# A change to a kernel

A Trainium2 kernel in Tile. Each change is traced through the code before it is run; then its result is given, and at the end why.

## The inputs

From the reference program:

~~~python
D_MODEL = 1024
BATCH = 1
SEQ = 256
DEPTH = 1
N_META = 16
EPS = 1e-6
D_HY = 512
HY_GROUPS = 8
HY_SHORT = 3
HY_EMB = 33
HY_BANDS = (HY_EMB - 1) // 2
HY_FFN = 64
HY_TARGET = 1e-2
HY_DECAY_HI = 0.3
HY_DECAY_LO = 1.5
D_RG = 1024
RG_HEADS = 8
RG_HEAD_DIM = D_RG // RG_HEADS
RG_CONV = 4
RG_C = 8.0
PEER_HEADS = 8
N_KEYS = 128
N_EXPERTS = N_KEYS * N_KEYS
D_KEY = 256
D_HALF = D_KEY // 2
PEER_TOPK = 16
PEER_CHUNK = 16
D_IN = 3 * D_HY + 2 * D_RG + 2 * D_MODEL
DEPTH_2 = 2
N_A = DEPTH_2 // 2
N_B = DEPTH_2 - N_A
HEAD_DIM = 64
CHUNK = 128
N_SG = 12
SG_WIDTH = N_SG * HEAD_DIM
DIL_PAIRS = ((128, 1), (512, 4), (2048, 16))
HEADS_PER_DIL = 4
N_DIL_HEADS = HEADS_PER_DIL * len(DIL_PAIRS)
DIL_Q_WIDTH = N_DIL_HEADS * HEAD_DIM
DIL_OUT_WIDTH = HEADS_PER_DIL * HEAD_DIM
N_MEM = 256
MEM_HEADS = 4
MEM_WIDTH = MEM_HEADS * HEAD_DIM
N_EXPERTS_2 = 16
N_EXPERT_GROUPS = 4
EXPERTS_PER_GROUP = N_EXPERTS_2 // N_EXPERT_GROUPS
TOP_K = 2
D_EXPERT = 1024
MOE_BLOCK = 128
def setup_inputs(seed=0):
    out = dict(first_inputs(seed))
    for name, value in second_inputs(seed + 1).items():
        if name != "x":
            out[name + "_2"] = value
    return out
def setup_inputs(seed=0):
    import zlib
    import numpy as np
    out = dict(_drawn_inputs(seed))
    spreads = {}
    factors = {'rg_gate_b': 4.338, 'sg_ln_g_2': 8.0, 'sg_ln_b_2': 8.0, 'hy_freq': 2.734}
    for name, (base, spread) in spreads.items():
        noise = np.random.default_rng([zlib.crc32(name.encode()), seed]).standard_normal(out[name].shape)
        drawn = base * np.exp(spread * noise) if base else spread * noise
        out[name] = __import__('jax').numpy.asarray(drawn.astype(out[name].dtype))
    for name, factor in factors.items():
        out[name] = (out[name] * factor).astype(out[name].dtype)
    return out
~~~

## The kernel

This version passes the check below. Parts that the changes do not touch are left out, as marked.

~~~python
import math
from contextlib import ExitStack
import numpy as np
import concourse.bass as bass
import concourse.tile as tile
from concourse import mybir
F32 = mybir.dt.float32
F32R = mybir.dt.float32r
I32 = mybir.dt.int32
U32 = mybir.dt.uint32
AF = mybir.ActivationFunctionType
ALU = mybir.AluOpType
AX = mybir.AxisListType
PSUM = bass.MemoryType.PSUM
P = 128
D = 1024
T = 256
# ... lines 18 to 20 left out
EPS = 1e-6
# ... lines 22 to 26 left out
HL_A = 2
# ... lines 28 to 35 left out
SG = 768
NE = 16
# ... lines 38 to 40 left out
E = mybir.EngineType
ENGINES = {E.PE, E.Activation, E.DVE, E.Pool}
def tpool(tc, **kw):
    return tc.tile_pool(reuse_waits="tile", **kw)
# ... lines 45 to 85 left out
def prep(inp):
# ... lines 87 to 92 left out
    parts = [("g_mix", i["g_mix"]), ("b_gate", i["b_gate"]), ("hcw", i["hy_conv_w"]), ("hcb", i["hy_conv_b"]),
# ... lines 94 to 132 left out
    a["w_v"] = _chunks(i["w_v_shared_2"])
# ... lines 134 to 144 left out
class K:
    def __init__(self, tc, a, ctx):
        self.tc, self.nc, self.a = tc, tc.nc, a
# ... lines 148 to 154 stand in the diff
        nc.vector.memset(self.eps6, EPS)
        self.mhalf = self.cst.tile([P, 1], F32, name="mhalf")
# ... lines 157 to 159 left out
        self.xt = ctx.enter_context(tpool(tc, name="xt", bufs=1))
    def buffers(self, ctx, name, ring, hl):
        self.rings.append((ctx.enter_context(tpool(self.tc, name="ring" + name, bufs=ring)), ring))
# ... lines 163 to 169 stand in the diff
        self.le = c[:, 0:128]
        self.lt16 = c[:, 128:192].bitcast(mybir.dt.bfloat16)
# ... lines 172 to 184 left out
        self.st = [room[:, i].rearrange("p (a b) -> p a b", a=4) for i in range(2)]
# ... lines 186 to 190 left out
        self.ps = self.eps.enter_context(tpool(self.tc, name="ps", bufs=4, space=PSUM))
# ... lines 192 to 200 left out
    def load(self, ap, w=2048, parts=1):
        t = self.slot()
        v = t[:, :w] if parts == 1 else t.rearrange("p (k f) -> p k f", k=parts)
        self.nc.sync.dma_start(v, ap)
        return t
    def load_rows(self, *rows):
        t = self.slot()
        out = []
        for n, r in enumerate(rows):
            v = t[:, n * D:n * D + r.shape[0]]
            self.nc.sync.dma_start(v, bass.AP(tensor=r.tensor, offset=r.offset, ap=[[0, P], [1, r.shape[0]]]))
            out.append(v)
        return out
    def split(self, w, pieces=1, pool=None, share=0, lo=True):
        if pool is None:
            self.hturn += 1
            pool = self.next(self.hls, self.hturn - 1)
        hi = pool.tile([P, 2048], F32R, name="hi")
        rest, lo = lo, pool.tile([P, 2048], F32R, name="lo")
        n = 2048 // min(pieces, 2)
        for c in range(0, 2048, n):
            self.nc.scalar.activation(hi[:, c:c + n], w[:, c:c + n], AF.Copy)
        n = 2048 // pieces
        for c in range(0, 2048 if rest else 0, n):
            o = slice(c, c + n)
            self.rest(w[:, o], hi[:, o], lo[:, o], self.nc.gpsimd if c + n > 2048 - share else None)
        return hi, lo
# ... lines 228 to 242 stand in the diff
    def bank(self):
        return self.ps.tile([P, 512], F32, name="bank")
    def wide(self):
        return self.ps.tile([P, 1024], F32, name="wide", bufs=2)
    def rsqrt(self, pool, v, eps, scale=1.0, name="rstd", r=None):
        r = pool.tile([P, 1], F32, name=name) if r is None else r
        self.nc.gpsimd.tensor_scalar(r, v, scale, eps, op0=ALU.mult, op1=ALU.add)
        self.nc.gpsimd.tensor_tensor(out=r, in0=r, in1=self.mhalf, op=ALU.pow)
        return r
    def mm3(self, ps, lhs, rhs, start, stop):
        mm = self.nc.tensor.matmul
        mm(ps, lhs[0], rhs[0], start=start, stop=False)
        mm(ps, lhs[0], rhs[1], start=False, stop=False)
        mm(ps, lhs[1], rhs[0], start=False, stop=stop)
def mixing(k, X):
    tc, nc, a, ident = k.tc, k.nc, k.a, k.ident
    es = ExitStack()
    k.ps = es.enter_context(tpool(tc, name="ps", bufs=8, space=PSUM))
# ... lines 261 to 275 left out
    with tpool(tc, name="pf", bufs=1) as pf:
# ... lines 277 to 306 left out
        with tc.manual_schedule(engines=ENGINES):
            nc.vector.memset(h2[64:65, :], 1.0)
            nc.scalar.activation(h1[:, 0:1], k.ones[:64, 0:1], AF.Sin)
            p1 = k.bank()
# ... lines 311 to 382 left out
        ps = k.bank()
# ... lines 384 to 388 left out
        ps = proj(ct)
        nc.scalar.activation(out, ps, AF.Identity, bias=vec("hcb", ct), scale=vec("hcw", 12 + ct))
# ... lines 391 to 395 left out
        ps = proj(12 + ct)
# ... lines 397 to 407 left out
    pr = er.enter_context(tpool(tc, name="pr", bufs=2))
# ... lines 409 to 414 left out
        I = pr.tile([P, 4, L], F32, name="I")
# ... lines 416 to 479 left out
        ps = proj(20 + ct, NM)
        nc.scalar.activation(gel[:, ct, :], ps, AF.Gelu_apprx_tanh)
    for c in range(4):
        ps = k.bank()
# ... lines 484 to 506 left out
        ps = proj(28 + ct, NM)
# ... lines 508 to 517 left out
    for c2 in range(4):
        w = k.load_split(a["rg_out"][c2])
        for q in range(2):
# ... lines 521 to 527 left out
            nc.scalar.activation(mp[0][:, ct, :], sg[:, ct, :], AF.Copy)
            k.rest(sg[:, ct, :], mp[0][:, ct, :], mp[1][:, ct, :])
    ss = [k.cst.tile([P, 4], F32, name=f"ss{i}") for i in range(2)]
    for c2 in range(4):
        w = k.load_split(a["w_out"][c2])
        for i in range(2):
            ps = k.bank()
            for j in range(8):
                k.mm3(ps[:, :256], [x[:, j, i * P:(i + 1) * P] for x in mp], [x[:, j, :] for x in w], j == 0, j == 7)
            o = X[i][:, c2 * 256:(c2 + 1) * 256]
            nc.vector.tensor_add(o, o, ps[:, :256])
            nc.scalar.activation(sg[:, i * 4 + c2, :], o, AF.Square, accum_out=ss[i][:, c2:c2 + 1])
    es.close()
    return ss
def bcast_row(k, pool, ap, n, name, bufs=None):
# ... lines 543 to 550 stand in the diff
            for j in range(4):
                nc.tensor.transpose(ps[:, j * P:(j + 1) * P], src[i][:, (q * 4 + j) * P:(q * 4 + j + 1) * P], k.ident)
            p3 = ps.rearrange("p (j t) -> p j t", j=4)
# ... lines 554 to 560 stand in the diff
    BF = mybir.dt.bfloat16
    HK, HALF, NP = 8, 64, 64
    es = ExitStack()
    pp = es.enter_context(tpool(tc, name="pp", bufs=1))
    accp = es.enter_context(tpool(tc, name="acc", bufs=1, space=PSUM))
    k.ps = es.enter_context(tpool(tc, name="ps", bufs=4, space=PSUM))
    e1f, e2f, cs, gt = [[pp.tile([P, P], F32, name=f"{n}{i}") for i in range(2)] for n in ("e1f", "e2f", "cs", "gt")]
    xT = k.halves()
    with tpool(tc, name="pn", bufs=1, side="right") as pn:
        fill(pn)
        g_ffn = bcast_row(k, pn, a["g_ffn"], D, "g_ffn")
        xn = [pn.tile([P, D], F32, name=f"xn{i}") for i in range(2)]
# ... lines 573 to 583 left out
    acc = [[accp.tile([P, 512], F32, name=f"acc{i}{q}") for q in range(2)] for i in range(2)]
    def keys(w):
        ps = k.bank()
# ... lines 587 to 592 left out
    sm = es1.enter_context(tpool(tc, name="sm", bufs=2))
    kT = sm.tile([P, 16, P], F32, name="kT", bufs=1)
# ... lines 595 to 597 left out
    def query(h):
        w = k.load_split(a["wq"][h], 8, PC, SH0)
        qT = sm.tile([P, 2, T], F32, name="qT")
# ... lines 601 to 605 left out
        sc = []
        for i in range(2):
# ... lines 608 to 611 left out
            sc.append(sm.tile([P, 256], F32, name=f"sc{i}"))
# ... lines 613 to 618 left out
        V.match_replace(out=rep, in_to_replace=vals[:, 0:8], in_values=src, imm_value=-3.0e38)
# ... lines 620 to 630 left out
        V.tensor_tensor(out=cand, in0=tv[:, 0, :, None].to_broadcast([P, 16, 16]),
                        in1=tv[:, 1, None, :].to_broadcast([P, 16, 16]), op=ALU.add)
# ... lines 633 to 646 left out
    sc = {0: query(0)}
# ... lines 648 to 662 left out
        V.tensor_tensor(out=g3, in0=c3, in1=c3[:, :, 0:1].to_broadcast([P, HK, 16]), op=ALU.subtract)
        nc.scalar.activation(gt[i], gt[i], AF.Exp)
        V.tensor_reduce(out=l, in_=g3, axis=AX.X, op=ALU.add)
        V.reciprocal(l, l)
        V.tensor_tensor(out=g3, in0=g3, in1=l[:, :, None].to_broadcast([P, HK, 16]), op=ALU.mult)
    es1.close()
    po = es.enter_context(tpool(tc, name="po", bufs=2))
# ... lines 670 to 674 left out
    for src, dst in ((e1f, eT[0]), (e2f, eT[1]), (gt, gr)):
# ... lines 676 to 686 left out
        V.tensor_tensor(out=B, in0=irep, in1=eT[1][:, None, ts].to_broadcast([P, P, 8]), op=ALU.is_equal)
        Q = po.tile([P, HALF, 8], BF, name="Q")
        V.tensor_tensor(out=Q, in0=irep[:, b * HALF:(b + 1) * HALF], in1=eT[0][:, None, ts].to_broadcast([P, HALF, 8]),
                        op=ALU.is_equal)
# ... lines 691 to 693 left out
        ps = k.bank()
# ... lines 695 to 700 left out
        ps = gates(0, g)
        ts = slice(g * 8, g * 8 + 8)
        V.tensor_tensor(out=first[:, :2 * c, ts], in0=first[:, :2 * c, ts], in1=ps[:, :2 * c, :], op=ALU.mult)
# ... lines 704 to 715 left out
    def parts(src):
        hi = po.tile([P, 2, T], F32R, name="shi")
        lo = po.tile([P, 2, T], F32R, name="slo")
# ... lines 719 to 728 left out
    def values(c):
        return k.load_split(a["peer_v"][c * 256:(c + 1) * 256].rearrange("(m p) d -> p m d", p=P), 2)
# ... lines 731 to 738 left out
    for c in range(NP // 2 - 1):
        pn, wn = parts(first[:, 2 * c + 2:2 * c + 4]), values(c + 1)
        nc.scalar.activation(second[:, c], gates(1, c), AF.Copy)
        add(c, p, w)
        p, w = pn, wn
    c = NP // 2 - 1
    nc.scalar.activation(second[:, c], gates(1, c), AF.Copy)
    u = k.load_split(a["uT"][c + 1])
    for c in range(c, NP):
        if c + 1 < NP:
            ps = keys(u)
        if c + 2 < NP:
            u = k.load_split(a["uT"][c + 2])
        if c + 1 < NP:
            pn = weigh(ps, c + 1)
# ... lines 754 to 773 stand in the diff
    mv = [pool.tile([P, 2], F32, name=f"mv{i}") for i in range(2)]
    r = []
    for i in range(2):
        nc.vector.bn_aggr(mv[i], st[i])
        r.append(k.rsqrt(pool, mv[i][:, 1:2], LN_EPS, name=f"rstd{i}"))
    for i in range(2):
        for c in range(0, n, step):
            o = x[i][:, c:c + step]
            nc.vector.scalar_tensor_tensor(out=o, in0=o, scalar=mv[i][:, 0:1], in1=g_row[:, c:c + step],
                                           op0=ALU.subtract, op1=ALU.mult)
            nc.vector.scalar_tensor_tensor(out=out[i][:, c:c + step], in0=o, scalar=r[i], in1=b_row[:, c:c + step],
                                           op0=ALU.mult, op1=ALU.add)
def mem_kv(k, pool, layers):
    nc, a = k.nc, k.a
    memT = [x.rearrange("p (k c) -> p k c", k=8) for x in k.split(k.load(a["memT"]), pool=pool)]
    for layer, (mkT, mv) in enumerate(layers):
        w = k.load_split(a["wmk"][layer])
        for c in range(2):
            ps = k.bank()
            for j in range(8):
                k.mm3(ps[:, :256], [x[:, j, c * P:(c + 1) * P] for x in w], [x[:, j, :] for x in memT], j == 0, j == 7)
            nc.scalar.activation(mkT[:, c, :], ps[:, :256], AF.Copy)
        w = k.load_split(a["wmv"][layer])
        for c in range(2):
            ps = k.bank()
            for j in range(8):
                k.mm3(ps[:, :256], [x[:, j, c * P:(c + 1) * P] for x in memT], [x[:, j, :] for x in w], j == 0, j == 7)
            nc.scalar.activation(mv[:, c, :], ps[:, :256], AF.Copy)
class MemAttention:
# ... lines 803 to 809 stand in the diff
            c, o = h % 2, h // 2 * 64
            nc.tensor.matmul(ps[:, h, :], self.qmT[o:o + 64, c, i * P:(i + 1) * P], self.mkT[o:o + 64, c, :],
                             start=True, stop=True)
        m = pool.tile([P, 4], F32, name="mam", bufs=1)
        l = pool.tile([P, 4], F32, name="mal", bufs=1)
        nc.vector.tensor_reduce(out=m, in_=ps, axis=AX.X, op=ALU.max)
        nc.vector.tensor_scalar(m, m, -0.125, None, op0=ALU.mult)
        pr = pool.tile([P, 4, 256], F32, name="sc1")
# ... lines 818 to 829 stand in the diff
                nc.tensor.transpose(pt[:, h, m, :], pr[:, h, m * P:(m + 1) * P], k.ident)
# ... lines 831 to 836 stand in the diff
            for m in range(2):
                nc.tensor.matmul(po[o:o + 64, c * P:(c + 1) * P], self.mv[:, m, c * P + o:c * P + o + 64], pT[:, h, m, :],
                                 start=m == 0, stop=m == 1)
        po = po[:, :2 * P].rearrange("p (c t) -> p c t", c=2)
        o = (slice(None), slice(None), slice(i * P, (i + 1) * P))
        nc.scalar.activation(self.moT[0][o], po, AF.Copy)
        k.rest(po, self.moT[0][o], self.moT[1][o])
class Weights:
    def __init__(self, k, layer):
        self.k, self.layer = k, layer
        seq = []
        for e in range(NE + 1):
            for kind, ee, c in (("g", e, 0), ("u", e, 0), ("d", e - 1, 0), ("g", e, 1), ("d", e - 1, 1), ("u", e, 1)):
                if 0 <= ee < NE:
                    seq += [(kind, ee, c, r) for r in range(2)]
        late = [x for x in seq if x[0] == "d" and x[1] >= NE - 2]
        self.seq = [x for x in seq if x not in late] + late
        self.raw, self.parts, self.n = {}, {}, 0
    def load(self, n):
        while self.n <= min(n, len(self.seq) - 1):
            kind, e, c, r = self.seq[self.n]
            w = self.k.a[{"g": "w_gate", "u": "w_up", "d": "w_down"}[kind]]
            self.raw[self.n] = self.k.load(w[self.layer, e, r * 512:(r + 1) * 512, c * 512:(c + 1) * 512].rearrange(
                "(k p) f -> p k f", p=P), parts=4)
            self.n += 1
    def begin(self, n, pool=None):
        self.load(n)
        w = self.raw.pop(n)
        self.parts[n] = hi, lo = self.k.split(w, 2, pool, lo=False)
        def rest(eng=None, c0=0, c1=2048):
            self.k.rest(w[:, c0:c1], hi[:, c0:c1], lo[:, c0:c1], eng)
        return rest
    def prepare(self, n, pieces=1, share=0):
        if n < len(self.seq):
            self.load(n)
            self.parts[n] = self.k.split(self.raw.pop(n), pieces, share=share)
def router_rows(k, room, layer):
    nc = k.nc
    w2 = room[:, :256].rearrange("p (j s e) -> p j s e", j=8, s=2)
    for s in range(2):
        nc.gpsimd.tensor_tensor(out=w2[:, :, s], in0=k.wr, in1=k.gb[:, layer, :, s, None].to_broadcast([P, 8, NE]),
                                op=ALU.mult)
    both = room[:, 256:256 + 2 * NE]
    nc.vector.tensor_reduce(out=both, in_=w2.rearrange("p j s e -> p (s e) j"), axis=AX.X, op=ALU.add)
    ps = k.bank()[:, :2 * NE]
    nc.tensor.matmul(ps, k.ones, both, start=True, stop=True)
# ... lines 883 to 889 stand in the diff
    nb = n // P
    last = D // n - 1
    st = [pool.tile([P, D // 256, 6], F32, name=f"st{i}") for i in range(2)]
# ... lines 893 to 899 stand in the diff
    def add(ps, c, i):
        z = X[i][:, c * n:(c + 1) * n]
        V.scalar_tensor_tensor(out=z, in0=z, scalar=ALPHA, in1=ps[:, :n], op0=ALU.mult, op1=ALU.add)
        for q in range(n // 256):
            V.bn_stats(st[i][:, c * n // 256 + q, :], z[:, q * 256:(q + 1) * 256])
    def turn(c, *tiles):
        m = len(tiles)
        pt = k.wide() if m == 2 else k.bank()
        pt = pt[:, :nb * m * P].rearrange("p (j t) -> p j t", j=nb)
        for i in tiles:
            for q in range(nb):
                o = (i % m) * P
                nc.tensor.transpose(pt[:, q, o:o + P], X[i][:, c * n + q * P:c * n + (q + 1) * P], k.ident)
        j = c * nb
        nc.scalar.activation(zT[j // 4][:, j % 4:j % 4 + nb, tiles[0] * P:(tiles[-1] + 1) * P], pt, AF.Copy)
    def logits(i, c0, c1):
# ... lines 916 to 934 stand in the diff
                               op0=ALU.subtract, op1=ALU.mult)
    def second(i, c):
        o = X[i][:, c * 512:(c + 1) * 512]
        nc.scalar.activation(o, o, AF.Copy, scale=k.rstd[i])
# ... lines 939 to 941 left out
        V.scalar_tensor_tensor(out=o, in0=both[:, :NE], scalar=k.mv[i][:, 0:1], in1=raw[:, i], op0=ALU.mult, op1=ALU.subtract)
        V.scalar_tensor_tensor(out=o, in0=o, scalar=k.rstd[i], in1=both[:, NE:], op0=ALU.mult, op1=ALU.subtract)
# ... lines 944 to 953 stand in the diff
    product(pss[1], 1, w, slice(0, nk // 2))
    turn(last, 0)
    product(pss[1], 1, w, slice(nk // 2, nk))
    spread(0)
    first(0, 0)
    logits(0, 0, last)
    add(pss[1], last, 1)
    spread(1)
    turn(last, 1)
    logits(1, 0, last)
    logits(0, last, last + 1)
    logits(1, last, last + 1)
    for _ in range(3):
# ... lines 967 to 974 left out
    def rest():
        first(1, 1)
        return second(1, 1)
    return rest
def layer_a(k, X, xT, mkT, mv):
    tc, nc, a = k.tc, k.nc, k.a
    es = ExitStack()
    k.banks()
    p1 = es.enter_context(tpool(tc, name="la", bufs=1))
    sm = es.enter_context(tpool(tc, name="lasm", bufs=2))
    u = [p1.tile([P, SG], F32, name=f"u{i}") for i in range(2)]
    gv2 = p1.tile([P, 2, SG], F32, name="gv")
    gv = [gv2[:, i] for i in range(2)]
    st = [p1.tile([P, 3, 6], F32, name=f"gst{i}") for i in range(2)]
    qmT = p1.tile([P, 2, T], F32, name="qmT")
# ... lines 990 to 1003 stand in the diff
            for j in range(8):
                k.mm3(ps[:, :256], [x[:, j, i * P:(i + 1) * P] for x in xT], [x[:, j, :] for x in w], j == 0, j == 7)
            o = dst[i][:, q * 256:(q + 1) * 256]
# ... lines 1007 to 1026 stand in the diff
            nc.tensor.matmul(ps[:, g * P:(g + 1) * P], wT[:, q * 4 + g, :],
                             gv2[:, :, (q * 4 + g) * 64:(q * 4 + g + 1) * 64], start=True, stop=True)
        p4 = ps.rearrange("p (g i d) -> p g i d", g=4, i=2)
        for i in range(2):
            s = sm.tile([P, 4, 64], F32, name="s")
# ... lines 1032 to 1038 stand in the diff
            for j in range(2):
                nc.tensor.transpose(pt[:, (j * 2 + i) * P:(j * 2 + i + 1) * P],
                                    u[i][:, q * 256 + j * P:q * 256 + (j + 1) * P], k.ident)
        p3 = pt.rearrange("p (j t) -> p j t", j=2)
# ... lines 1043 to 1060 stand in the diff
    tc, nc, a = k.tc, k.nc, k.a
    es = ExitStack()
# ... lines 1063 to 1075 stand in the diff
    v = [p1.tile([P, SG], F32, name=f"v{i}") for i in range(2)]
    mixT = [p1.tile([P, 2, T], F32R, name=f"mixT{s}") for s in range(2)]
# ... lines 1078 to 1089 stand in the diff
        for g in range(3):
            slope = float(np.float32(2.0) ** np.float32(-8.0 * (g * 4 + hh + 1) / 12.0))
            nc.gpsimd.tensor_scalar(t[:, g, :], k.rel, -slope, None, op0=ALU.mult)
        nc.gpsimd.tensor_add(t, t, k.msk)
        bias[hh] = t
    def weights(hh):
        for i in range(2):
            nk = P * (i + 1)
            ps = k.wide().rearrange("p (g n) -> p g n", n=256)[:, :3, :nk]
            for g in range(3):
                c, o = (g * 4 + hh) // 2, (hh % 2) * 64
                nc.tensor.matmul(ps[:, g, :], qT[o:o + 64, c, i * P:(i + 1) * P], kT[o:o + 64, c, :nk],
                                 start=True, stop=True)
# ... lines 1103 to 1113 stand in the diff
    def turn(hh):
        pT[hh] = sm.tile([P, 9, P], F32, name="pT").rearrange("p (g m) t -> p g m t", g=3)
        for i in range(2):
            t = sc.pop((hh, i))
            pt = k.wide().rearrange("p (g n) -> p g n", n=256)[:, :3, :P * (i + 1)]
            for g in range(3):
                for m in range(i + 1):
                    nc.tensor.transpose(pt[:, g, m * P:(m + 1) * P], t[:, g, m * P:(m + 1) * P], k.ident)
            o = pT[hh][:, :, i:2 * i + 1, :].rearrange("p g m t -> p g (m t)")
            if i:
                nc.vector.tensor_copy(o, pt)
            else:
                nc.scalar.activation(o, pt, AF.Copy)
    def mix(hh):
        c, o = hh // 2, (hh % 2) * 64
        for i in range(2):
            n = 0
            for g in range(3):
                vc = (g * 4 + hh) * 64
                for m in range(i + 1):
                    nc.tensor.matmul(po[o:o + 64, c * T + i * P:c * T + (i + 1) * P], v[m][:, vc:vc + 64],
                                     pT[hh][:, g, i + m, :], start=n == 0, stop=n == 3 * (i + 1) - 1)
                    n += 1
# ... lines 1137 to 1167 stand in the diff
    turn(2)
    mix(1)
    turn(3)
# ... lines 1171 to 1177 stand in the diff
    nc = k.nc
    V = nc.vector
# ... lines 1180 to 1188 left out
    def bc(v, m):
        return v[:, :, None].to_broadcast([P, v.shape[1], m])
    def red(x, op):
        o = t(x.shape[1])
        V.tensor_reduce(out=o, in_=x, axis=AX.X, op=op)
# ... lines 1194 to 1196 left out
        V.tensor_tensor(out=o, in0=x, in1=y, op=op)
        return o
    def parts(i, c):
        x, hi, lo = (x[:, c * 512:(c + 1) * 512] for x in (X[i], *hp[i]))
# ... lines 1201 to 1203 left out
    pr, s = t(2, NE), t(2)
# ... lines 1205 to 1217 left out
    V.tensor_tensor(out=pr, in0=pr, in1=bc(s, NE), op=ALU.mult)
# ... lines 1219 to 1222 left out
        V.tensor_tensor(out=pairs[:, :, o:o + 4 - d], in0=s4[:, :, :4 - d], in1=s4[:, :, d:], op=ALU.add)
# ... lines 1224 to 1229 left out
    V.tensor_scalar(off, off, 1.0, 1e30, op0=ALU.subtract, op1=ALU.mult)
    sm = tt(s4, off.rearrange("p i g -> p (i g)")[:, :, None].to_broadcast([P, 8, 4]), ALU.add)
    sm = sm.rearrange("p (i g) c -> p i (g c)", i=2)
    top, rest = t(2, 8), t(2, NE)
# ... lines 1234 to 1237 left out
        V.match_replace(out=rest[:, i, :], in_to_replace=top[:, i, :], in_values=sm[:, i, :], imm_value=-3e38)
# ... lines 1239 to 1244 left out
    V.tensor_scalar(key, M, -1000.0, 1000.0, op0=ALU.mult, op1=ALU.add)
    V.tensor_tensor(out=key, in0=key, in1=pk[:, :2 * NE].rearrange("p (i e) -> p i e", i=2), op=ALU.add)
# ... lines 1247 to 1249 left out
    def finish():
        for f in late:
            f()
        V.tensor_reduce(out=most, in_=pn[:, :NE], axis=AX.X, op=ALU.max)
    def gates():
        pm = tt(pr, M, ALU.mult)
        s = red(pm, ALU.add)
        V.tensor_scalar(s, s, ALPHA, None, op0=ALU.mult)
# ... lines 1258 to 1264 stand in the diff
    gt = rt.tile([P, 2, NE], F32, name="gt")
    key = rt.tile([P, 2, NE], F32, name="key")
    most = rt.tile([P, 1], I32, name="most")
    st = k.st
# ... lines 1269 to 1288 stand in the diff
    def slots(e):
        for i in range(2):
            nc.gpsimd.tensor_scalar(Pm[i][e // 4][:, e % 4, :], k.iota, key[:, i, e:e + 1], None, op0=ALU.is_equal)
    xgp = es.enter_context(tpool(tc, name="xg", bufs=1))
    psm = es.enter_context(tpool(tc, name="psm", bufs=1, space=PSUM))
    def bank(n):
        return psm.tile([P, 512], F32, name=n)
    XG = [xgp.tile([P, 4, 8, 2, CAP], F32R, name="xg")]
    late = ExitStack()
# ... lines 1298 to 1301 left out
    def dispatch(q, j, name="pt"):
        ps = bank(name) if isinstance(name, str) else name
# ... lines 1304 to 1308 left out
        src = ps.rearrange("p (s e c) -> p e s c", s=2, e=4)
# ... lines 1310 to 1327 left out
    def multiply(n):
# ... lines 1329 to 1331 left out
        ps = psum[kind, e, c]
        hi, lo = parts.pop(n)
# ... lines 1334 to 1355 left out
    def turn(e):
        act = ACT.pop(e)
        pt = bank("pt")
        for j in range(8):
            nc.tensor.transpose(pt[:, j * 64:(j + 1) * 64], act[:, j * P:(j + 1) * P], k.ident[:64, :64])
        AT[e] = rows(e + 1)[:, 0] if e == NE - 1 else XG[2].tile([P, 8, 2, CAP], F32R, name="aT", bufs=1)
        p3 = pt.rearrange("p (j c) -> p j c", j=8)
        nc.scalar.activation(AT[e][:, :, 0, :], p3, AF.Copy)
        nc.vector.tensor_tensor(out=AT[e][:, :, 1, :], in0=p3, in1=AT[e][:, :, 0, :].bitcast(F32), op=ALU.subtract)
# ... lines 1365 to 1374 left out
        ps = psum.pop(("d", e, c))
# ... lines 1376 to 1383 left out
    def begin(i, c):
        nc.tensor.matmul(y[i][c], k.ident, X[i][:, c * 512:(c + 1) * 512], start=True, stop=False)
# ... lines 1386 to 1395 left out
    sm = es.enter_context(tpool(tc, name="msm", bufs=2))
# ... lines 1397 to 1400 left out
    for n, (kind, e, c, r) in enumerate(seq):
        multiply(n)
        if r:
# ... lines 1404 to 1416 left out
            else:
                later(n, down, e, c)
                later(n + 1 if n + 1 < len(seq) else n, combine, e, c)
        if e % 4 == 2 and e // 4 + 1 < NE // 4 and kind != "d":
            later(n, dispatch, e // 4 + 1, "gu".index(kind) * 2 + c * 4 + r)
        for f, args in todo.pop(n, []):
            f(*args)
        if n < 3:
            prepare(n + 4, 2 - n // 2)
        elif n == 3:
            early.close()
            pool = late.enter_context(tpool(tc, name="late", bufs=2, side="right"))
            XG += [pool.tile([P, XGB - 4, 8, 2, CAP], F32R, name="xg2", bufs=1), pool]
        else:
            m = n + 5 - len(seq)
            prepare(n + 3, *((1,), (2, 1024), (4, 1024))[max(m, 0)] if m < 3 else ())
# ... lines 1433 to 1444 stand in the diff
    es.close()
    overflow(k, layer, X, gt, key, most, y, stats)
    with tpool(tc, name="ln2", bufs=1) as sm, tpool(tc, name="tps", bufs=4, space=PSUM) as k.ps, \
            tc.manual_schedule(engines=ENGINES):
        nb = [sm.tile([P, 1], F32, name=f"nb{i}") for i in range(2)]
# ... lines 1450 to 1456 stand in the diff
    tc, nc, a = k.tc, k.nc, k.a
    n = nc.values_load(most[0:1, 0:1], min_val=0, max_val=T)
    with tc.If(n > OVC), ExitStack() as es:
        p1 = es.enter_context(tpool(tc, name="ov", bufs=1))
        k.ps = es.enter_context(tpool(tc, name="ovps", bufs=2, space=PSUM))
        xT = p1.tile([P, 8, T], F32, name="xT")
        transpose_rows(k, X, xT, None)
        gov = p1.tile([P, 2, NE], F32, name="gov")
        far = p1.tile([P, 2, NE], F32, name="far")
        nc.vector.scalar_tensor_tensor(out=gov, in0=key, scalar=float(OVC), in1=gt, op0=ALU.is_ge, op1=ALU.mult)
        nc.vector.tensor_scalar(far, key, 999.0, None, op0=ALU.is_lt)
        nc.vector.tensor_mul(gov, gov, far)
        act = [p1.tile([P, D], F32, name=f"act{i}") for i in range(2)]
        aT = p1.tile([P, 8, T], F32, name="aT")
        sg = p1.tile([P, 256], F32, name="sg")
        w = [p1.tile([P, 8, 256], F32, name=f"w{i}") for i in range(2)]
        with tc.For_i(0, NE, 1) as e:
            def quarter(name, c, dst):
                src = a[name][layer, bass.ds(e, 1), :, c * 256:(c + 1) * 256]
                nc.sync.dma_start(dst, src.rearrange("e (k p) f -> p (e k) f", p=P))
            def product(lhs, wt, i):
                ps = k.bank()[:, :256]
                for j in range(8):
                    nc.tensor.matmul(ps, lhs[:, j, i * P:(i + 1) * P], wt[:, j, :], start=j == 0, stop=j == 7)
                return ps
# ... lines 1482 to 1499 left out
def emit(tc, a, out):
    with ExitStack() as ctx:
        k = K(tc, a, ctx)
        nc = k.nc
        px = ctx.enter_context(tpool(tc, name="px", bufs=1))
        X = [px.tile([P, D], F32, name=f"X{i}") for i in range(2)]
        sums = mixing(k, X)
        pk = ctx.enter_context(tpool(tc, name="mkv", bufs=1))
        kv = [[pk.tile([P, 2, 256], F32, name=f"m{n}{i}") for n in "kv"] for i in range(2)]
        xT = []
# ... lines 1510 to 1516 stand in the diff
                V.tensor_scalar(nb[i], k.mv[i][:, 0:1], k.rstd[i], -1.0, op0=ALU.mult, op1=ALU.mult)
# ... lines 1518 to 1523 stand in the diff
                V.tensor_scalar(X[1][:, c * 512:(c + 1) * 512], y[1][c], k.mv[1][:, 0:1], k.rstd[1],
                                op0=ALU.subtract, op1=ALU.mult)
            for q in range(4):
# ... lines 1527 to 1535 left out
                o = (slice(None), slice(q * 2, q * 2 + 2))
                V.tensor_copy(hi[o], full)
# ... lines 1538 to 1545 left out
        def store(pool, y, nb, g, b):
# ... lines 1547 to 1561 left out
            second(0, 0)
            second(0, 1)
# ... lines 1564 to 1576 stand in the diff
    arrays = prep(inputs)
# ... lines 1578 to 1582 left out
    out = nc.dram_tensor("out", (T, D), F32, kind="ExternalOutput").ap()
# ... lines 1584 to 1586 left out
    return r.results[0]["out"].reshape(1, T, D)
~~~

## The check

Each version is built for the chip and then run in the instruction-level simulator with its race detector on. The run must end, and the outputs must be finite and agree with the reference within bounds. A version can fail by a data race, a semaphore race, a deadlock, NaN or inf, wrong values, a read of memory that it has not written, or a refusal by the build. The simulator fills memory that was never written with NaN and refuses most reads of bytes that still belong to an earlier tile. Tile gives a tile its slot at its first write; tiles of one tag take their slots in the order in which the code first writes them, while other ready work may be reordered; a deadlock over slots is found when the kernel is built.

## Change 1, to the kernel above

~~~diff
--- before.py
+++ after.py
@@ -148,7 +148,7 @@
         nc = self.nc
         self.cst = ctx.enter_context(tpool(tc, name="cst", bufs=1))
         self.rings, self.hls, self.turn, self.hturn = [], [], 0, 0
-        self.to_come, self.ready = [], []
+        self.queue, self.ready = [], []
         self.buffers(ctx, "a", RING_A, HL_A)
         self.ident = self.cst.tile([P, P], F32, name="ident")
         self.eps6 = self.cst.tile([P, 1], F32, name="eps6")
@@ -163,7 +163,9 @@
         self.hls.append((ctx.enter_context(tpool(self.tc, name="hl" + name, bufs=hl)), hl))
         self.turn = self.hturn = 0
     def grow(self, ctx):
+        n = self.hturn
         self.buffers(ctx, "b", RING_B, HL_B)
+        self.hturn = n % HL_A
         pool = ctx.enter_context(tpool(self.tc, name="pack", bufs=1))
         c = pool.tile([P, CST], F32, name="cpack")
         self.nc.scalar.dma_start(c, self.a["c_pack"])
@@ -228,15 +230,13 @@
     def rest(self, w, hi, lo, eng=None):
         (eng or self.nc.vector).tensor_tensor(out=lo, in0=w, in1=hi.bitcast(F32), op=ALU.subtract)
         return lo
-    def ahead(self, pieces=1, share=0, lo=True):
-        if not self.to_come:
-            return lambda: None
-        w = self.load(self.to_come.pop(0))
-        hi, lo = parts = self.split(w, pieces, share=share, lo=lo)
-        self.ready.append([x.rearrange("p (k c) -> p k c", k=8) for x in parts])
-        return lambda: self.rest(w, hi, lo, self.nc.gpsimd)
-    def take(self, ap, pieces=1):
-        return self.ready.pop(0) if self.ready else self.load_split(ap, pieces=pieces)
+    def chunk(self, ap, k=8, pieces=2, share=0):
+        return lambda: self.ready.append(self.load_split(ap, k, pieces, share))
+    def step(self, *args):
+        if self.queue:
+            self.queue.pop(0)(*args)
+    def take(self):
+        return self.ready.pop(0)
     def load_split(self, ap, k=8, pieces=1, share=0):
         hi, lo = self.split(self.load(ap, parts=k if len(ap.shape) > 2 else 1), pieces, share=share)
         return [x.rearrange("p (k c) -> p k c", k=k) for x in (hi, lo)]
@@ -543,8 +543,9 @@
     t = pool.tile([P, n], F32, name=name, **({"bufs": bufs} if bufs else {}))
     k.nc.scalar.dma_start(t, bass.AP(tensor=ap.tensor, offset=ap.offset, ap=[[0, P], [1, n]]))
     return t
-def transpose_rows(k, src, hi, lo, tiles=(0, 1)):
+def transpose_rows(k, src, hi, lo, tiles=(0, 1), now=True):
     nc = k.nc
+    rest = []
     for i in tiles:
         for q in range(2):
             ps = k.bank()
@@ -554,7 +555,10 @@
             o = (slice(None), slice(q * 4, q * 4 + 4), slice(i * P, (i + 1) * P))
             nc.scalar.activation(hi[o], p3, AF.Copy)
             if lo is not None:
-                k.rest(p3, hi[o], lo[o])
+                rest.append(lambda p3=p3, o=o: k.rest(p3, hi[o], lo[o]))
+                if now:
+                    rest.pop()()
+    return rest
 def peer(k, X, sums, fill, then):
     tc, nc, a = k.tc, k.nc, k.a
     V = nc.vector
@@ -754,20 +758,29 @@
         add(c, p, w)
         if c + 1 < NP:
             p, w = pn, values(c + 1)
+            if c + 2 == NP:
+                k.step()
     g_fin = bcast_row(k, po, a["g_final"], D, "g_fin", 1)
     half = [slice(c * 512, (c + 1) * 512) for c in range(2)]
-    for i in range(2):
-        ss = [pp.tile([P, 1], F32, name=f"fs{i}{c}") for c in range(2)]
-        for c, s in enumerate(half):
-            V.tensor_add(X[i][:, s], X[i][:, s], acc[i][c])
-            h = po.tile([P, 512], F32, name="h")
-            nc.scalar.activation(h, X[i][:, s], AF.Square, accum_out=ss[c])
-        nc.gpsimd.tensor_add(ss[0], ss[0], ss[1])
-        r = k.rsqrt(pp, ss[0], EPS, 1.0 / D, f"rf{i}")
-        for s in half:
-            V.scalar_tensor_tensor(out=X[i][:, s], in0=X[i][:, s], scalar=r, in1=g_fin[:, s],
-                                   op0=ALU.mult, op1=ALU.mult)
-        then(i)
+    with tc.manual_schedule(engines=ENGINES):
+        r = []
+        for i in range(2):
+            ss = [pp.tile([P, 1], F32, name=f"fs{i}{c}") for c in range(2)]
+            for c, s in enumerate(half):
+                V.tensor_add(X[i][:, s], X[i][:, s], acc[i][c])
+                h = po.tile([P, 512], F32, name="h")
+                nc.scalar.activation(h, X[i][:, s], AF.Square, accum_out=ss[c])
+            nc.gpsimd.tensor_add(ss[0], ss[0], ss[1])
+            r.append(k.rsqrt(pp, ss[0], EPS, 1.0 / D, f"rf{i}"))
+        rest = []
+        for i in range(2):
+            for s in half:
+                V.scalar_tensor_tensor(out=X[i][:, s], in0=X[i][:, s], scalar=r[i], in1=g_fin[:, s],
+                                       op0=ALU.mult, op1=ALU.mult)
+            rest += then(i)
+        for q in range(2):
+            for f in rest[q::2]:
+                f()
     es.close()
 def layer_norm_rows(k, pool, x, st, g_row, b_row, out, n=D, step=512):
     nc = k.nc
@@ -803,7 +816,7 @@
     def __init__(self, k, pool, qmT, mkT, mv, moT):
         self.k, self.pool, self.qmT, self.mkT, self.mv, self.moT = k, pool, qmT, mkT, mv, moT
         self.pr = {}
-    def weights(self, i):
+    def scores(self, i):
         k, nc, pool = self.k, self.k.nc, self.pool
         ps = k.wide().rearrange("p (h n) -> p h n", h=4)
         for h in range(4):
@@ -818,12 +831,14 @@
         for h in range(4):
             nc.scalar.activation(pr[:, h, :], ps[:, h, :], AF.Exp, bias=m[:, h:h + 1], scale=0.125,
                                  accum_out=l[:, h:h + 1])
-        nc.vector.reciprocal(l, l)
-        nc.gpsimd.tensor_tensor(out=pr, in0=pr, in1=l[:, :, None].to_broadcast([P, 4, 256]), op=ALU.mult)
-        self.pr[i] = pr
-    def mix(self, i):
+        self.pr[i] = pr, l
+    def norm(self, i):
+        pr, l = self.pr[i]
+        self.k.nc.vector.reciprocal(l, l)
+        self.k.nc.gpsimd.tensor_tensor(out=pr, in0=pr, in1=l[:, :, None].to_broadcast([P, 4, 256]), op=ALU.mult)
+    def turn(self, i):
         k, nc, pool = self.k, self.k.nc, self.pool
-        pr = self.pr.pop(i)
+        pr = self.pr[i][0]
         pt = k.wide().rearrange("p (h m t) -> p h m t", h=4, m=2)
         for h in range(4):
             for m in range(2):
@@ -831,6 +846,10 @@
         pT = pool.tile([P, 9, P], F32, name="pT")[:, :8].rearrange("p (h m) t -> p h m t", h=4)
         nc.scalar.activation(pT[:, 0:2], pt[:, 0:2], AF.Copy)
         nc.vector.tensor_copy(pT[:, 2:4], pt[:, 2:4])
+        self.pr[i] = pT
+    def mix(self, i):
+        k, nc = self.k, self.k.nc
+        pT = self.pr.pop(i)
         po = k.bank()
         for h in range(4):
             c, o = h % 2, h // 2 * 64
@@ -883,7 +902,7 @@
     both = room[:, 256 + 2 * NE:256 + 4 * NE]
     nc.scalar.activation(both, ps, AF.Copy)
     return w2, both
-def out_proj_ln(k, pool, sm, name, cat, nk, X, layer, router):
+def out_proj_ln(k, pool, sm, cat, nk, X, layer, router, hook=None):
     tc, nc, a = k.tc, k.nc, k.a
     V = nc.vector
     n = 2048 // nk
@@ -893,7 +912,7 @@
     zT = [sm.tile([P, 4, 256], F32, name="sc1") for i in range(2)]
     w2, both = router
     raw = k.wide().rearrange("p (i e) -> p i e", i=2)[:, :, :NE]
-    wt = k.moe = Weights(k, layer)
+    wt = k.moe
     def product(ps, i, w, part=slice(None)):
         for m, (j, parts) in list(enumerate(cat))[part]:
             k.mm3(ps[:, :n], [x[:, i * P:(i + 1) * P] for x in parts], [x[:, j, :] for x in w], m == 0, m == nk - 1)
@@ -916,19 +935,24 @@
         for j in range(c0 * nb, c1 * nb):
             nc.tensor.matmul(raw[:, i], zT[j // 4][:, j % 4, i * P:(i + 1) * P], w2[:, j, 0], start=j == 0, stop=j == 7)
     for c in range(last):
-        w = k.load_split(a[name][c], nk)
+        w = k.take()
         for i in range(2):
             ps = k.bank()
-            product(ps, i, w)
+            if c == i == 0 and hook:
+                product(ps, i, w, slice(0, 6))
+                hook()
+                product(ps, i, w, slice(6, nk))
+            else:
+                product(ps, i, w)
             add(ps, c, i)
+        k.step()
         if c:
             turn(c - 1, 0, 1)
-    w = k.load_split(a[name][last], nk)
+    w = k.take()
     g, b = k.load_rows(a["ln1_g"][layer], a["ln1_b"][layer])
     wt.load(8)
     warm = pool.tile([P, 1], F32, name="warm")
     nc.scalar.activation(warm, st[0][:, last - 1, 0:1], AF.Exp, scale=0.0)
-    wt.prepare(0, 2, 1024)
     def first(i, c):
         o = X[i][:, c * 512:(c + 1) * 512]
         V.scalar_tensor_tensor(out=o, in0=o, scalar=k.mv[i][:, 0:1], in1=g[:, c * 512:(c + 1) * 512],
@@ -944,10 +968,7 @@
     def spread(i):
         V.bn_aggr(k.mv[i], st[i])
         k.rsqrt(None, k.mv[i][:, 1:2], LN_EPS, r=k.rstd[i])
-    k.region = ExitStack()
-    k.region.enter_context(tc.manual_schedule(engines=ENGINES))
     pss = [k.bank() for i in range(2)]
-    wt.prepare(1, 2, 1024)
     product(pss[0], 0, w)
     turn(last - 1, 0, 1)
     add(pss[0], last, 0)
@@ -990,14 +1011,24 @@
     moT = [p1.tile([P, 2, T], F32R, name=f"moT{s}") for s in range(2)]
     mixT = [p1.tile([P, 6, T], F32R, name=f"mixT{s}") for s in range(2)]
     ma = MemAttention(k, sm, qmT, mkT, mv, moT)
-    w = k.load_split(a["w_in_a"][6], pieces=4)
+    k.region = ExitStack()
+    k.region.enter_context(tc.manual_schedule(engines=ENGINES))
+    for _ in range(2):
+        k.step()
+    sgw = k.load(a["sgwT"], 1536).rearrange("p (g n) -> p g n", n=P)
+    wT = p1.tile([P, 12, P], F32, name="wT")
+    sgb = p1.tile([P, 12], F32, name="sgb")
+    nc.scalar.dma_start(sgb, a["sg_bT"])
+    w = k.take()
+    ps = [k.bank() for c in range(2)]
+    for j in range(8):
+        for c in range(2):
+            k.mm3(ps[c][:, :T], [x[:, j, c * P:(c + 1) * P] for x in w], [x[:, j, :] for x in xT], j == 0, j == 7)
     for c in range(2):
-        ps = k.bank()
-        for j in range(8):
-            k.mm3(ps[:, :T], [x[:, j, c * P:(c + 1) * P] for x in w], [x[:, j, :] for x in xT], j == 0, j == 7)
-        nc.scalar.activation(qmT[:, c, :], ps[:, :T], AF.Copy)
+        nc.scalar.activation(qmT[:, c, :], ps[c][:, :T], AF.Copy)
+    k.step()
     def inner(c):
-        w = k.load_split(a["w_in_a"][c], pieces=2)
+        w = k.take()
         dst, q = (u, c) if c < 3 else (gv, c - 3)
         for i in range(2):
             ps = k.bank()
@@ -1007,20 +1038,7 @@
             nc.scalar.activation(o, ps[:, :256], AF.Gelu)
             if c >= 3:
                 nc.vector.bn_stats(st[i][:, q, :], o)
-    ma.weights(0)
-    ma.weights(1)
-    inner(3)
-    sgw = k.load(a["sgwT"], 1536).rearrange("p (g n) -> p g n", n=P)
-    wT = p1.tile([P, 12, P], F32, name="wT")
-    nc.gpsimd.tensor_tensor(out=wT, in0=sgw[:, :12, :], in1=k.le[:, None, :].to_broadcast([P, 12, P]), op=ALU.mult)
-    sgb = p1.tile([P, 12], F32, name="sgb")
-    nc.scalar.dma_start(sgb, a["sg_bT"])
-    inner(4)
-    ma.mix(0)
-    lg, lb = k.load_rows(a["sg_ln_g"], a["sg_ln_b"])
-    inner(5)
-    ma.mix(1)
-    layer_norm_rows(k, sm, gv, st, lg, lb, gv, SG, 256)
+        k.step()
     def spread(q):
         ps = k.bank()
         for g in range(4):
@@ -1032,7 +1050,7 @@
             nc.vector.tensor_tensor(out=s, in0=p4[:, :, i, :],
                                     in1=sgb[:, q * 4:q * 4 + 4, None].to_broadcast([P, 4, 64]), op=ALU.add)
             uu = u[i][:, q * 256:(q + 1) * 256]
-            nc.gpsimd.tensor_mul(uu, uu, s.rearrange("p g d -> p (g d)"))
+            (nc.vector if q == 2 else nc.gpsimd).tensor_mul(uu, uu, s.rearrange("p g d -> p (g d)"))
     def turn(q):
         pt = k.bank()
         for i in range(2):
@@ -1043,18 +1061,31 @@
         o = (slice(None), slice(q * 2, q * 2 + 2))
         nc.scalar.activation(mixT[0][o], p3, AF.Copy)
         k.rest(p3, mixT[0][o], mixT[1][o])
+    ma.scores(0)
+    inner(3)
+    ma.norm(0)
+    ma.scores(1)
+    lg, lb = k.load_rows(a["sg_ln_g"], a["sg_ln_b"])
+    inner(4)
+    ma.norm(1)
+    nc.gpsimd.tensor_tensor(out=wT, in0=sgw[:, :12, :], in1=k.le[:, None, :].to_broadcast([P, 12, P]), op=ALU.mult)
+    ma.turn(0)
+    inner(5)
+    ma.mix(0)
+    ma.turn(1)
+    layer_norm_rows(k, sm, gv, st, lg, lb, gv, SG, 256)
     inner(0)
+    ma.mix(1)
     spread(0)
     inner(1)
+    turn(0)
     spread(1)
-    turn(0)
+    router = router_rows(k, sm.tile([P, 9, P], F32, name="pT").rearrange("p a b -> p (a b)"), 0)
     inner(2)
-    router = router_rows(k, sm.tile([P, 9, P], F32, name="pT").rearrange("p a b -> p (a b)"), 0)
+    turn(1)
     spread(2)
-    turn(1)
-    turn(2)
     cat = [(6 + j, [x[:, j, :] for x in moT]) for j in range(2)] + [(j, [x[:, j, :] for x in mixT]) for j in range(6)]
-    rest = out_proj_ln(k, p1, sm, "w_out_a", cat, 8, X, 0, router)
+    rest = out_proj_ln(k, p1, sm, cat, 8, X, 0, router, lambda: turn(2))
     es.close()
     return rest
 def layer_b(k, X, xT, mkT, mv, rows):
@@ -1063,13 +1094,14 @@
     k.banks()
     p1 = es.enter_context(tpool(tc, name="lb", bufs=1))
     sm = es.enter_context(tpool(tc, name="lbsm", bufs=2))
-    def projT(name, c, dst, j0):
-        w = k.take(a[name][c], pieces=4 if j0 == 0 else 2)
+    def projT(dst, j0, outer=False):
+        w = k.take()
         ps = [k.bank() for q in range(2)]
-        for q, j in [(q, j) for j in range(8) for q in range(2)] if c == 3 else [(q, j) for q in range(2) for j in range(8)]:
+        for q, j in [(q, j) for j in range(8) for q in range(2)] if outer else [(q, j) for q in range(2) for j in range(8)]:
             k.mm3(ps[q][:, :T], [x[:, j, q * P:(q + 1) * P] for x in w], [x[:, j, :] for x in xT], j == 0, j == 7)
             if j == 7:
                 nc.scalar.activation(dst[:, j0 + q, :], ps[q][:, :T], AF.Copy)
+        k.step()
     qT = p1.tile([P, 6, T], F32, name="qT")
     kT = p1.tile([P, 6, T], F32, name="kT")
     qmT = sm.tile([P, 3, 256], F32, name="bias")
@@ -1078,12 +1110,13 @@
     moT = [p1.tile([P, 2, T], F32R, name=f"moT{s}") for s in range(2)]
     ma = MemAttention(k, sm, qmT, mkT, mv, moT)
     def values(c):
-        w = k.load_split(a["w_v"][c], pieces=2)
+        w = k.take()
         for i in range(2):
             ps = k.bank()
             for j in range(8):
                 k.mm3(ps[:, :256], [x[:, j, i * P:(i + 1) * P] for x in xT], [x[:, j, :] for x in w], j == 0, j == 7)
             nc.scalar.activation(v[i][:, c * 256:(c + 1) * 256], ps[:, :256], AF.Copy)
+        k.step()
     bias, sc, pT = {}, {}, {}
     def offsets(hh):
         t = sm.tile([P, 3, 256], F32, name="bias")
@@ -1103,11 +1136,18 @@
             t = sm.tile([P, 4 if i else 3, nk], F32, name=f"sc{i}")[:, :3]
             nc.vector.scalar_tensor_tensor(out=t, in0=ps, scalar=0.125, in1=bias[hh][:, :, P - i * P:],
                                            op0=ALU.mult, op1=ALU.add)
-            m = sm.tile([P, 1], F32, name="m")
-            l = sm.tile([P, 1], F32, name="l")
+            sc[hh, i] = t
+        for i in range(2):
+            t = sc[hh, i]
+            m = sm.tile([P, 1], F32, name=f"m{i}")
+            l = sm.tile([P, 1], F32, name=f"l{i}")
             nc.vector.tensor_reduce(out=m, in_=t, axis=AX.XY, op=ALU.max)
             nc.vector.tensor_scalar(m, m, -1.0, None, op0=ALU.mult)
             nc.scalar.activation(t, t, AF.Exp, bias=m, accum_out=l)
+            sc[hh, i] = t, l
+    def norm(hh):
+        for i in range(2):
+            t, l = sc[hh, i]
             nc.vector.reciprocal(l, l)
             nc.scalar.activation(t, t, AF.Copy, scale=l)
             sc[hh, i] = t
@@ -1137,31 +1177,41 @@
         if hh % 2:
             nc.scalar.activation(mixT[0][:, c, :], po[:, c * T:(c + 1) * T], AF.Copy)
             k.rest(po[:, c * T:(c + 1) * T], mixT[0][:, c, :], mixT[1][:, c, :])
-    projT("w_in_b", 3, qmT, 0)
-    ma.weights(0)
-    projT("w_k", 0, kT, 0)
-    ma.weights(1)
-    projT("w_in_b", 0, qT, 0)
+    k.region = ExitStack()
+    k.region.enter_context(tc.manual_schedule(engines=ENGINES))
+    projT(qmT, 0, True)
+    ma.scores(0)
+    projT(kT, 0)
+    ma.norm(0)
+    ma.scores(1)
+    projT(qT, 0)
+    ma.norm(1)
+    ma.turn(0)
+    projT(kT, 2)
     ma.mix(0)
+    ma.turn(1)
+    projT(qT, 2)
+    ma.mix(1)
     offsets(0)
-    projT("w_k", 1, kT, 2)
-    ma.mix(1)
-    projT("w_in_b", 1, qT, 2)
+    offsets(1)
     rows()
-    projT("w_k", 2, kT, 4)
-    projT("w_in_b", 2, qT, 4)
+    projT(kT, 4)
+    projT(qT, 4)
+    values(0)
     weights(0)
-    offsets(1)
     weights(1)
-    values(0)
+    norm(0)
+    norm(1)
+    offsets(2)
+    offsets(3)
+    values(1)
     turn(0)
-    offsets(2)
     weights(2)
-    values(1)
+    weights(3)
+    norm(2)
+    norm(3)
+    values(2)
     turn(1)
-    offsets(3)
-    weights(3)
-    values(2)
     router = router_rows(k, sm.tile([P, 3, 256], F32, name="bias").rearrange("p a b -> p (a b)"), 1)
     po = k.bank()
     mix(0)
@@ -1171,7 +1221,7 @@
     mix(2)
     mix(3)
     cat = [(2 + j, [x[:, j, :] for x in moT]) for j in range(2)] + [(j, [x[:, j, :] for x in mixT]) for j in range(2)]
-    rest = out_proj_ln(k, p1, sm, "w_out_b", cat, 4, X, 1, router)
+    rest = out_proj_ln(k, p1, sm, cat, 4, X, 1, router)
     es.close()
     return rest
 def route(k, pool, X, rest, prepare, hp, gt, key, most):
@@ -1258,7 +1308,7 @@
         V.reciprocal(s, s)
         V.tensor_tensor(out=gt, in0=pm, in1=bc(s, NE), op=ALU.mult)
     return finish, gates
-def moe(k, layer, X, rest, then):
+def moe(k, w, X, rest, then):
     tc, nc, a = k.tc, k.nc, k.a
     es0, es = ExitStack(), ExitStack()
     rt = es0.enter_context(tpool(tc, name="mrt", bufs=1))
@@ -1269,20 +1319,20 @@
     pm = es.enter_context(tpool(tc, name="mo", bufs=1))
     hp = k.halves((2, D))
     hp = [[x[:, i, :] for x in hp] for i in range(2)]
-    seq, parts, prepare = k.moe.seq, k.moe.parts, k.moe.prepare
+    layer, seq, parts, prepare = w.layer, w.seq, w.parts, w.prepare
     psum, todo = {}, {}
     def stats(i, c):
         for q in range(2):
             nc.vector.bn_stats(st[i][:, c * 2 + q, :], y[i][c][:, q * 256:(q + 1) * 256])
     early, rp = ExitStack(), ExitStack()
     ep = early.enter_context(tpool(tc, name="early", bufs=1, side="right"))
-    finish, gates_of = route(k, rp.enter_context(tpool(tc, name="rt", bufs=1, side="right")), X, rest, k.moe.begin, hp, gt, key, most)
+    finish, gates_of = route(k, rp.enter_context(tpool(tc, name="rt", bufs=1, side="right")), X, rest, w.begin, hp, gt, key, most)
     Pm = [[pm.tile([P, 4, CAP], F32R, name=f"Pm{i}{q}") for q in range(4)] for i in range(2)]
     for i in range(2):
         nc.vector.tensor_tensor(out=Pm[i][0], in0=k.iota[:, None, :].to_broadcast([P, 4, CAP]),
                                 in1=key[:, i, :4, None].to_broadcast([P, 4, CAP]), op=ALU.is_equal)
     finish()
-    lo3 = k.moe.begin(3, ep)
+    lo3 = w.begin(3, ep)
     k.eps.close()
     psy = es0.enter_context(tpool(tc, name="psy", bufs=1, space=PSUM))
     y = [[psy.tile([P, 512], F32, name=f"y{i}{c}") for c in range(2)] for i in range(2)]
@@ -1433,12 +1483,11 @@
         m = n + 2 - len(seq)
         if m >= 0:
             if m:
-                k.ahead(2, 1024)
+                k.step()
             for i in range(2):
                 stats(i, m)
             if m == 0:
-                k.ahead(2, 1024)
-    last = k.ahead(2, lo=False)
+                k.step()
     g, b = k.load_rows(a["ln2_g"][layer], a["ln2_b"][layer])
     k.region.close()
     late.close()
@@ -1450,7 +1499,6 @@
         for i in range(2):
             nc.vector.bn_aggr(k.mv[i], st[i])
             k.rsqrt(None, k.mv[i][:, 1:2], LN_EPS / ALPHA ** 2, r=k.rstd[i])
-        last()
         then(sm, y, nb, g, b)
     es0.close()
 def overflow(k, layer, X, gt, key, most, y, stats):
@@ -1510,7 +1558,7 @@
         def turn(i):
             if i == 0:
                 xT[:] = k.halves()
-            transpose_rows(k, X, *xT, tiles=(i,))
+            return transpose_rows(k, X, *xT, (i,), False)
         V = nc.vector
         def scaled(i, c, y, nb):
             if c == 0:
@@ -1518,6 +1566,7 @@
             nc.scalar.activation(X[i][:, c * 512:(c + 1) * 512], y[i][c], AF.Identity, bias=nb[i], scale=k.rstd[i])
         later = []
         def enter(pool, y, nb, g, b):
+            k.step()
             hi, lo = xT[:] = k.halves()
             for c in range(2):
                 scaled(0, c, y, nb)
@@ -1564,13 +1613,22 @@
             first(1, 1)
             second(1, 1)
             save(1, 0)
+        def plan(layer, name, inner):
+            k.moe = Weights(k, layer)
+            for n, (w, i) in enumerate(inner):
+                k.queue.append(k.chunk(a[w][i], share=2048 if n == 0 or n == 2 and layer else 1024 if n < 3 else 0))
+            k.queue += [k.chunk(w, 8 // (layer + 1), 2) for w in a[name]]
+            k.queue += [lambda n=n, m=k.moe: m.prepare(n, 2, 1024) for n in range(2)]
+        plan(0, "w_out_a", [("w_in_a", c) for c in (6, 3, 4, 5, 0, 1, 2)])
         peer(k, X, sums, lambda p: mem_kv(k, p, kv), turn)
         k.grow(ctx)
         rest = layer_a(k, X, xT, *kv[0])
-        k.to_come = [a["w_in_b"][3], a["w_k"][0], a["w_in_b"][0]]
-        moe(k, 0, X, rest, enter)
+        moe_a = k.moe
+        plan(1, "w_out_b", [("w_in_b", 3), ("w_k", 0), ("w_in_b", 0), ("w_k", 1), ("w_in_b", 1), ("w_k", 2), ("w_in_b", 2),
+                            ("w_v", 0), ("w_v", 1), ("w_v", 2)])
+        moe(k, moe_a, X, rest, enter)
         rest = layer_b(k, X, xT, *kv[1], *later)
-        moe(k, 1, X, rest, store)
+        moe(k, k.moe, X, rest, store)
 def kernel(**inputs):
     import concourse.bacc as _bacc
     from concourse.bass_utils import run_bass_kernel_spmd as _run
~~~

### Trace

1. Hunks in order.
- `to_come` becomes `queue`, and `grow` keeps `hturn = n % HL_A`.
- `ahead`/`take(ap)` become `chunk`/`step`/`take()`, which touch the ring tiles and the `hi`/`lo` tiles.
- `transpose_rows` may return deferred `rest` lambdas.
- `peer` gains one `k.step()`, and its tail goes under `manual_schedule`.
- `MemAttention` splits into `scores`/`norm`/`turn`/`mix` (tags `mam`, `mal`, `sc1`, `pT`).
- `out_proj_ln` takes queued chunks, gains a hook, and loses its two `prepare` calls and its region opening.
- `layer_a` opens the region early and is reordered.
- `layer_b` gets new `projT`/`values`, `weights` split into `weights`/`norm`, tags `m0`,`m1`,`l0`,`l1`, and a new order over `bias`, `sc0`, `sc1`, `pT`, `wide`, `bank`.
- `moe` takes a `Weights`. `emit` gets `plan`.

2. Does queue 0 match its consumers? It holds 7 inner + 4 `w_out_a` chunks + 2 prepares = 13. Steps are 1 (peer), 2 + 1 (`layer_a` head), 6 (`inner`), 3 (`range(last)`, n = 256, last = 3), also 13. The eleventh chunk is pushed at c = 0, before `w = k.take()` for the last product. Names run 6,3,4,5,0,1,2, matching `inner(3),4,5,0,1,2`.

3. Queue 1 holds 10 + 2 + 2 = 14. Steps are 2 at the end of `moe`, 1 in `enter`, 7 `projT`, 3 `values`, and 1 in `out_proj_ln` (n = 512, last = 1): 14. The chunk order w_in_b3, k0, b0, k1, b1, k2, b2, v0, v1, v2 equals the `projT`/`values` order. `k = 8 // (layer + 1)` is 8, then 4, equal to `nk`.

4. `hi`/`lo` occupancy: two steps in `layer_a` on top of peer's give three prepared pairs; each later step follows the last matmul of the taken pair, so three stay live. At the end of `layer_a` they are chunk 10, prepare 0 and prepare 1. `HL_B`, `next` and the total split count are left out, so which pool the third pair falls in cannot be checked. Iterating `a[name]` also rests on unseen code.

5. Peer tail: each `then(i)` now returns its lambdas. Four banks `ps` are held (two per i), with `bufs=4` in that pool. `rest[q::2]` picks (i0,q0),(i1,q0), then the q1 pair. The `lo` halves are all written before `es.close()`. `p3=p3, o=o` binds each view. Closed.

6. MemAttention: `mal` has `bufs=1` and `l` now lives until `norm`. In `layer_a` the order is scores(0), norm(0), scores(1), norm(1), so the second `l` follows the last read of the first. `layer_b` has the same order. `pT` in `layer_a`: turn(0), turn(1), then the router's, which needs `mix(0)`; that stands earlier.

7. Hook: `cat` is moT 0,1, then mixT 0..5. `slice(0, 6)` reaches mixT 3, and `turn(2)` writes mixT 4,5 (`q * 2` to `q * 2 + 2`) before `slice(6, nk)`. Its transposes use another `bank`. `turn(0)` and `turn(1)` are traced earlier, after `spread(0)` and `spread(1)`. Correct order.

8. `sgw` sits in the ring across chunks 3, 4, 5 and one row load before `wT` is made. By `wt.load(8)` rows plus raw 2..8, eight tiles, are traced ahead of their use, so the ring likely has room for four loads beside it.

9. `layer_b`, tag `bias`, `bufs=2`: qmT, offsets 0, 1, 2, 3, router. offsets(1) needs qmT's end; both `scores` stand before. offsets(2) and (3) need weights(0) and (1), both before. The router needs weights(2), before. Holds.

10. Tags `sc0`/`sc1`: is there a free slot each time? The tile is `sm.tile([P, 4 if i else 3, nk], F32, name=f"sc{i}")`, with no `bufs`, from `lbsm`, `bufs=2`. MemAttention's two `sc1` tiles end with `ma.turn(0)` and `ma.turn(1)`, before any `weights`.
- weights(0): slot A of `sc0` and of `sc1`.
- weights(1): slot B of each.
- norm(0), norm(1) rewrite them in place.
- turn(0): transposes read tile 0; slot A becomes free.
- weights(2): slot A.
- weights(3): needs a third live tile. Tile 2 is read by `turn(2)`, much later. Tile 1 is read by `turn(1)`, which now stands after norm(2), norm(3) and values(2).
So weights(3) must wait for turn(1). In the removed order turn(1) stood before weights(3).

11. Could the hardware queues run turn(1) early and so free slot B? The whole stretch lies under `k.region.enter_context(tc.manual_schedule(engines=ENGINES))`, opened at the head of this part and closed only in `moe`, so PE, Activation, DVE and Pool keep the written order. PE's written order is: weights(3) score matmuls for i = 0 and i = 1, values(2) matmuls, then turn(1) transposes. The score matmuls could proceed without `sc`, so the question is what turn(1)'s transposes need.

12. They need `pt = k.wide()`. `wide` has `bufs=2`. weights(3) takes both: i = 0 and i = 1 each call `k.wide()`. Each is freed only by its reader `nc.vector.scalar_tensor_tensor(out=t, in0=ps, ...)`. That DVE instruction for i = 0 writes the `sc0` tile of hh = 3, which has no slot until turn(1)'s PE transposes have read tile 1. turn(1)'s transposes for i = 0 need a `wide` that only that instruction releases. The cycle is:
- DVE stt of weights(3), i = 0, waits for the `sc0` slot, held until turn(1) transposes;
- turn(1) transposes wait for a `wide` slot, held until that stt.
Even if order were relaxed, tiles of one tag are first written in code order, so turn(1)'s `wide` cannot pass weights(3)'s. The cycle does not depend on timing or data.

13. Does `norm(1)` or an early `pop` release the tile? `sc[hh, i] = t` only restores the handle. `turn` reads it with `t = sc.pop((hh, i))` and transposes from it. The release depends on all accessors, the transposes included, so the tile is live.

14. Remaining places. `m{i}`/`l{i}` have `bufs=2` each; weights 0,1 use two, the `m{i}` end in `weights` and norms 0,1 end the `l{i}`, then weights 2,3 use two: sufficient. `pT` of turn(2) needs mix(0), and that of turn(3) needs mix(1); both stand earlier. `moe` reads `w.layer`, `w.seq`, and `moe_a` is saved before `plan(1, ...)`. `rest` on Pool touches SBUF only.

15. Weighing: queues, chunk order, the hook and most tags close. The `sc0`/`sc1` tags in `layer_b` demand three live tiles from two slots, and the only release stands behind a `wide` held by the waiting instruction. This is certain on every schedule and would be met at slot allocation during the build, before any value is computed. The forecast is a deadlock.

Verdict before the run: it deadlocks (chance of passing: 4 in 100).

### Result

The version deadlocked.

~~~text
DeadlockException: Deadlock detected!
Tile w_19206 (needed by I-19207, InstDMACopy from kernel.py::206) is waiting for a slot of tag 'w' (without tag= or offset=, a tile's tag is its name) of pool 'ringb' (bufs=4); all of that tag's slots are held by w_18816, w_18819, w_18821, w_18823.
Tile w_18829 (needed by I-18830, InstDMACopy from kernel.py::206) is waiting for a slot of tag 'w' (without tag= or offset=, a tile's tag is its name) of pool 'ringa' (bufs=4); all of that tag's slots are held by w_18673, w_18808, w_18825, w_18827.
Tile sc0_18595 (needed by I-18596, InstTensorScalarPtr from kernel.py::1137) is waiting for a slot of tag 'sc0' (without tag= or offset=, a tile's tag is its name) of pool 'lbsm' (bufs=2); all of that tag's slots are held by sc0_18459, sc0_18573.
Tile wide_18682 (needed by I-18683, InstMatmult from kernel.py::1161) is waiting for a slot of tag 'wide' (without tag= or offset=, a tile's tag is its name) of pool 'ps' (bufs=2); all of that tag's slots are held by wide_18591, wide_18597.
If the tiles on a line above must be live at the same time, raise bufs= for their tag or give some of them another tag.
  line 1642, in kernel: with tile.TileContext(nc) as tc:
~~~

## Trying a fix

Steps 10 to 12 found it. `sc0_18595` is the tile of `weights(3)`, blocked by `sc0_18459` (head 1) and `sc0_18573` (head 2). `wide_18682` belongs to `turn(1)`, blocked by the score tiles `wide_18591` and `wide_18597`. `turn(1)` must precede `weights(3)`; the ring waits likely only follow.

~~~diff
--- before.py
+++ after.py
@@ -1207,4 +1207,5 @@
     values(1)
     turn(0)
+    turn(1)
     weights(2)
     weights(3)
@@ -1212,5 +1213,4 @@
     norm(3)
     values(2)
-    turn(1)
     router = router_rows(k, sm.tile([P, 3, 256], F32, name="bias").rearrange("p a b -> p (a b)"), 1)
     po = k.bank()
~~~

With both turns ahead, the `sc0` and `sc1` tiles of heads 0 and 1 are free before `weights(2)` and `weights(3)` write theirs. The two `pT` slots suffice, since the memory mixes end earlier and `turn(2)` still follows `mix(0)`. Each `wide` of a turn ends with its copy, and no tile is added. The ring waits should clear once Activation reaches the queued splits. The main risk is a second fault in the last part of the kernel that this build never reached. Chance of passing: 80 in 100.

The patched version passed the check.

The run confirms that the order closed the cycle and that no later fault stops this check; the patched version was not run on a chip. The patch cures the fault, giving up `weights(2)`, `weights(3)` and `values(2)` ahead of `turn(1)`. "`turn(1)` must precede `weights(3)`" holds for two slots and the turns in this order: a third for `sc0` and `sc1`, space permitting, would do too. By the code, `turn(1)` between `weights(2)` and `weights(3)` would suffice. The ring remark was a guess; the pass bears it out, since the patch changes no load.

## Why change 1 failed

The rule that decides the case comes from the check: a tile gets its slot at its first write, and tiles of one tag are first written in code order. A tile whose release waits for such a write, here through the `wide` slots, therefore cannot be released in time to serve it.

The kernel before the change ran `turn(1)` before `offsets(3)` and `weights(3)`, so no more than two heads held score tiles at once.

On a chip. The build stops while the instructions are being ordered, so no program exists and nothing reaches a chip.

The trace in hindsight. The forecast was right, and by the real cause. Steps 10 to 12 decided it.

One detail in step 12 is false: "need a `wide` that only that instruction releases". Two `wide` tiles are held, and the reader of the i = 1 tile would free one as well. It is stuck too, because it follows the i = 0 reader in DVE's written order and its `sc1` tile has no slot either. The cycle stands.

Step 4 left the pool of the third `hi`/`lo` pair open because lines are left out. Neither run names that pool. The patched version, which leaves those lines alone, passes, so the third pair causes no fault in this check.

To carry over. When calls that allocate, use and release tiles are reordered, count for every tag the tiles live at each new first write against `bufs`. Where the count exceeds `bufs`, check whether the releasing instruction itself waits for the blocked one, by a slot of another tag, by data or by the order kept on an engine.
